# Two-layer transformer trunk with mixed attention, cross-attention and gated feed-forward

A Trainium2 kernel in Tile, and a series of changes to it. Each change is traced through the code, then its result is given.

The kernel carries eight [128, 256] tiles of `h` through two layers, each made of `mixer`, `cross` and `ffn`, and ends with a scaled final norm. Weight blocks stream from DRAM through `wraw` and `wsp`, where each is split into a rounded F32R part and a remainder, and `proj` accumulates three matmuls per slice of a block in one PSUM bank. `Stats` gathers sums of squares in three `sq` slots, and `finish` turns them into the norm factors `r` and `rb` with matmuls against `ones` and a diagonal built from `ident`. Constants live in the tiles `const` and `small`, while short-lived values rotate through tagged slots such as the 22 of `gh` and `gl`. The tile framework records every access and places the waits for read after write, write after read and write after write, across engines and DMAs.

## The inputs

The reference program's inputs, by name, type and shape:

~~~text
x: float32 [1, 256, 1024]
mem: float32 [1, 256, 1024]
positions: int32 [1, 256]
norm_mix_g: float32 [2, 1024]
norm_xa_g: float32 [2, 1024]
norm_mem_g: float32 [2, 1024]
norm_ffn_g: float32 [2, 1024]
ab_w_in: float32 [1, 1024, 3072]
ab_w_out: float32 [1, 1024, 1024]
fox_w_in: float32 [1, 1024, 3088]
fox_b_f: float32 [1, 16]
fox_w_out: float32 [1, 1024, 1024]
xa_w_q: float32 [2, 1024, 256]
xa_w_kv: float32 [2, 1024, 512]
xa_w_out: float32 [2, 256, 1024]
ffn_w_up: float32 [2, 1024, 5632]
ffn_conv_w: float32 [2, 3, 5632]
ffn_conv_b: float32 [2, 5632]
ffn_w_down: float32 [2, 2816, 1024]
final_norm_g: float32 [1024]
~~~

## The kernel

This version passes the check below.

~~~python
from contextlib import ExitStack
import numpy as np
import concourse.bass as bass
import concourse.tile as tile
from concourse import mybir
from concourse._compat import with_exitstack
F32 = mybir.dt.float32
F32R = mybir.dt.float32r
BF16 = mybir.dt.bfloat16
I32 = mybir.dt.int32
AF = mybir.ActivationFunctionType
ALU = mybir.AluOpType
AX = mybir.AxisListType
P = 128
T = 256
D = 1024
KD = D // P
DH = 64
DFF = 2816
KF = DFF // P
BLK = 1024
EPS = 1e-6
SCALE = DH ** -0.5
MASKED = -1e30
G_MIX, G_XA, G_MEM, G_FFN, G_FIN = 0, 16, 32, 48, 64
C_CONV = 72
C_BF = C_CONV + 2 * 4 * 2 * KF
C_FREQ = C_BF + 1
N_SMALL = C_FREQ + 1
K_ID, K_TRI, K_NONE, K_ONE, K_ROT, K_MASK = 0, 128, 256, 384, 512, 640
N_CONST = 640 + 384
DOWN = ((0, 8), (8, 15), (15, 22))
TWO_PI = 6.283185307179586
MAGIC = 12582912.0
def _pieces():
    rest, out = TWO_PI, []
    for bits in (8, 8, 8, 24):
        e = int(np.floor(np.log2(rest)))
        q = 2.0 ** (e - bits + 1)
        c = float(np.floor(rest / q) * q)
        out.append(c)
        rest -= c
    return out
class Block:
    def __init__(self, hi, lo):
        self.hi = hi
        self.lo = lo
@with_exitstack
def trunk(ctx: ExitStack, tc: tile.TileContext, a: dict, out: bass.AP):
    nc = tc.nc
    pool = lambda name, bufs=1, **kw: ctx.enter_context(tc.tile_pool(name=name, bufs=bufs, **kw))
    cst = pool("cst")
    wraw = pool("wraw", 7)
    wsp = pool("wsp", 5)
    act = pool("act", 1)
    tmp = pool("tmp", 2)
    psA = pool("psA", 3, space=bass.MemoryType.PSUM)
    psS = pool("psS", 2, space=bass.MemoryType.PSUM)
    psT = pool("psT", 2, space=bass.MemoryType.PSUM)
    psM = pool("psM", 1, space=bass.MemoryType.PSUM)
    def bank(pl, tag, width=512):
        return pl.tile([P, 512], F32, tag=tag, name=tag)[:, :width]
    def block(src, cols=BLK):
        raw = wraw.tile([P, BLK], F32, tag="raw", name="raw")
        hi = wsp.tile([P, BLK], F32R, tag="whi", name="whi")
        lo = wsp.tile([P, BLK], F32R, tag="wlo", name="wlo")
        s = slice(0, cols)
        nc.sync.dma_start(raw[:, s], src)
        nc.scalar.activation(hi[:, s], raw[:, s], AF.Copy)
        nc.vector.tensor_sub(lo[:, s], raw[:, s], hi[:, s].bitcast(F32))
        return Block(hi, lo)
    xT = [act.tile([P, T], F32, tag=f"h{k}", name=f"h{k}") for k in range(KD)]
    for k in range(KD):
        nc.sync.dma_start(xT[k], a["x"][:, k * T:(k + 1) * T])
    small = cst.tile([P, N_SMALL], F32, name="small")
    nc.sync.dma_start(small, a["small"])
    const = cst.tile([P, N_CONST], F32, name="const")
    ident = const[:, K_ID:K_ID + P]
    tri = const[:, K_TRI:K_TRI + P]
    negones = const[:, K_NONE:K_NONE + P]
    ones = const[:, K_ONE:K_ONE + P]
    rot = const[:, K_ROT:K_ROT + P]
    cmask = const[:, K_MASK:K_MASK + 384]
    half = cst.tile([P, 2], F32, name="half")
    nc.gpsimd.memset(half, -0.5)
    def col(c):
        return small[:, c:c + 1]
    def split_ps(ps, hi, lo):
        nc.scalar.activation(hi, ps, AF.Copy)
        nc.vector.tensor_sub(lo, ps, hi.bitcast(F32))
    def split_scaled(src, g, hi, lo):
        nc.scalar.activation(hi, src, AF.Copy, scale=g)
        nc.vector.scalar_tensor_tensor(lo, src, g, hi.bitcast(F32), op0=ALU.mult, op1=ALU.subtract)
    class Stats:
        def __init__(self):
            self.acc = None
            self.n = 0
        def add(self, h):
            sq = tmp.tile([P, T], F32, tag="sq", name="sq", bufs=3)
            nc.scalar.activation(sq, h, AF.Square)
            self.n += 1
            if self.n == KD:
                self.last = sq
            elif self.acc is None:
                self.acc = sq
            else:
                nc.gpsimd.tensor_tensor(sq, sq, self.acc, op=ALU.add)
                self.acc = sq
        def finish(self, row=True, keep=""):
            ps = bank(psM, "misc")
            for t in range(2):
                s = slice(t * P, (t + 1) * P)
                nc.tensor.matmul(ps[:, 2 * t:2 * t + 1], self.acc[:, s], ones[:, 0:1], start=True, stop=False)
                nc.tensor.matmul(ps[:, 2 * t:2 * t + 1], self.last[:, s], ones[:, 0:1], start=False, stop=True)
            ms = tmp.tile([P, 2], F32, tag="ms", name="ms")
            nc.vector.tensor_scalar(ms, ps[:, 0:4:2], 1.0 / D, EPS, op0=ALU.mult, op1=ALU.add)
            r = act.tile([P, 2], F32, tag="rcol" + keep, name="rcol", bufs=1 if keep else 2)
            nc.gpsimd.tensor_tensor(r, ms, half, op=ALU.pow)
            dg = tmp.tile([P, T], F32, tag="diag", name="diag", bufs=1)
            for t in range(2):
                nc.vector.tensor_scalar(dg[:, t * P:(t + 1) * P], ident, r[:, t:t + 1], None, op0=ALU.mult)
            pb = bank(psM, "misc")
            nc.tensor.matmul(pb[:, :T], ones, dg, start=True, stop=True)
            rb = act.tile([P, T], F32, tag="rrow" + keep, name="rrow", bufs=1 if keep else 2)
            nc.scalar.copy(rb, pb[:, :T])
            return r, rb
    def normed(h, g0, tag, stats=None):
        hs, ls = [], []
        for k in range(KD):
            hi = act.tile([P, T], F32R, tag=tag + "h", name=tag + "h", bufs=NB[tag])
            lo = act.tile([P, T], F32R, tag=tag + "l", name=tag + "l", bufs=NB[tag])
            split_scaled(h[k], col(g0 + k), hi, lo)
            hs.append(hi)
            ls.append(lo)
        return hs, ls
    NB = {"x": 8, "g": 22}
    def proj(b, off, xs, k0=0, ps=None, first=True, last=True, m=P):
        xh, xl = xs
        ps = bank(psA, "acc", T) if ps is None else ps
        n = len(xh)
        for k in range(n):
            s = slice(off + k * m, off + k * m + m)
            nc.tensor.matmul(ps[:m], b.hi[:, s], xh[k], start=first and k == 0, stop=False)
            nc.tensor.matmul(ps[:m], b.hi[:, s], xl[k], start=False, stop=False)
            nc.tensor.matmul(ps[:m], b.lo[:, s], xh[k], start=False, stop=last and k == n - 1)
        return ps
    def proj_nat(bs, xs, t):
        xh, xl = xs
        ps = bank(psA, "acc", T)
        s = slice(t * P, (t + 1) * P)
        for k in range(KD):
            b = bs[k // 4]
            w = slice((k % 4) * T, (k % 4 + 1) * T)
            nc.tensor.matmul(ps, xh[k][:, s], b.hi[:, w], start=k == 0, stop=False)
            nc.tensor.matmul(ps, xh[k][:, s], b.lo[:, w], start=False, stop=False)
            nc.tensor.matmul(ps, xl[k][:, s], b.hi[:, w], start=False, stop=k == KD - 1)
        return ps
    def head_out(po, hb, v, vc, pt):
        nc.tensor.matmul(po[hb:hb + DH, 0:T], v[0][:, vc:vc + DH], pt[:, 0:T], start=True, stop=False)
        nc.tensor.matmul(po[hb:hb + DH, P:T], v[1][:, vc:vc + DH], pt[:, T:T + P], start=False, stop=True)
    def pair_split(po):
        oh = act.tile([P, T], F32R, tag="gh", name="oh", bufs=NB["g"])
        ol = act.tile([P, T], F32R, tag="gl", name="ol", bufs=NB["g"])
        split_ps(po, oh, ol)
        return oh, ol
    def stick_scores(q, k, hb):
        h = slice(hb, hb + DH)
        z = bank(psS, "sc", 384)
        nc.tensor.matmul(z[:, 0:T], k[h, 0:P], q[h, 0:T], start=True, stop=True)
        nc.tensor.matmul(z[:, T:384], k[h, P:T], q[h, P:T], start=False, stop=True, skip_group_check=True)
        e = tmp.tile([P, 384], F32, tag="s1", name="s1")
        nc.scalar.activation(e, z, AF.Abs)
        nc.scalar.activation(e, e, AF.Exp, scale=-1.0)
        nc.scalar.activation(e, e, AF.Ln, bias=1.0)
        sp = tmp.tile([P, 384], F32, tag="s2", name="s2")
        nc.vector.scalar_tensor_tensor(sp, z, 0.0, e, op0=ALU.max, op1=ALU.add)
        for c in (0, T):
            nc.gpsimd.affine_select(sp[:, c:c + P], sp[:, c:c + P], [[1, P]], ALU.is_gt, 0.0,
                                    base=0, channel_multiplier=-1)
        acc = dict(start=False, stop=True, skip_group_check=True)
        nc.tensor.matmul(z[:, 0:T], tri, sp[:, 0:T], **acc)
        nc.tensor.matmul(z[:, T:384], tri, sp[:, T:384], **acc)
        nc.tensor.matmul(z[:, P:T], negones, sp[:, T:384], **acc)
        pt = tmp.tile([P, 384], F32, tag="pt", name="pt", bufs=3)
        nc.scalar.activation(pt, z, AF.Exp)
        for c in (0, T):
            nc.gpsimd.affine_select(pt[:, c:c + P], pt[:, c:c + P], [[1, P]], ALU.is_gt, 0.0,
                                    base=0, channel_multiplier=-1)
        return pt
    def soft_scores(q, k, hb, decay=None):
        h = slice(hb, hb + DH)
        s = bank(psS, "sc", 384)
        for c, qs, n in ((P, slice(P, T), T), (0, slice(0, P), P)):
            d = s[:, c:c + n]
            nc.tensor.matmul(d, q[h, qs], k[h, 0:n], start=c > 0, stop=decay is None, skip_group_check=True)
            if decay is not None:
                nc.tensor.matmul(d, decay[0][:, qs], decay[1][:, 0:n], start=False, stop=True, skip_group_check=True)
        p = tmp.tile([P, 384], F32, tag="s1", name="s1")
        mx = tmp.tile([P, 2], F32, tag="mx", name="mx")
        sm = tmp.tile([P, 2], F32, tag="sm", name="sm")
        cut = (slice(0, P), slice(P, 384))
        for i, c in enumerate(cut):
            nc.vector.tensor_tensor_reduce(p[:, c], s[:, c], cmask[:, c], 1.0, -3.0e38, op0=ALU.add, op1=ALU.max,
                                           accum_out=mx[:, i:i + 1])
        nc.vector.tensor_scalar(mx, mx, -1.0, None, op0=ALU.mult)
        for i, c in enumerate(cut):
            nc.scalar.activation(p[:, c], p[:, c], AF.Exp, bias=mx[:, i:i + 1], accum_out=sm[:, i:i + 1])
        nc.vector.reciprocal(sm, sm)
        for i, c in enumerate(cut):
            nc.vector.tensor_scalar(p[:, c], p[:, c], sm[:, i:i + 1], None, op0=ALU.mult)
        ps = bank(psT, "tr", 384)
        for c in (0, P, T):
            nc.tensor.transpose(ps[:, c:c + P], p[:, c:c + P], ident)
        pt = tmp.tile([P, 384], F32, tag="pt", name="pt", bufs=3)
        nc.scalar.copy(pt, ps)
        return pt
    def rope_tables():
        pi = act.tile([P, T], I32, tag="gh", name="ropei", bufs=NB["g"])
        nc.sync.dma_start(pi, a["positions"].partition_broadcast(P))
        f = lambda n: act.tile([P, T], F32, tag="gh", name=n, bufs=NB["g"])
        ang, kk, kh, kp = f("ra"), f("rk"), f("rh"), f("rp")
        eng = nc.gpsimd
        eng.tensor_copy(ang, pi)
        eng.tensor_scalar(ang, ang, col(C_FREQ), None, op0=ALU.mult)
        c = _pieces()
        def reduce(parts):
            eng.tensor_scalar(kk, ang, 1.0 / TWO_PI, MAGIC, op0=ALU.mult, op1=ALU.add)
            eng.tensor_scalar(kk, kk, -MAGIC, None, op0=ALU.add)
            if parts:
                eng.tensor_scalar(kh, kk, MAGIC * 2048.0, -MAGIC * 2048.0, op0=ALU.add, op1=ALU.add)
                eng.tensor_tensor(kk, kk, kh, op=ALU.subtract)
            for i, ci in enumerate(c):
                for n in (kh, kk) if parts else (kk,):
                    eng.tensor_scalar(kp, n, ci, None, op0=ALU.mult)
                    eng.tensor_tensor(ang, ang, kp, op=ALU.subtract)
        reduce(True)
        reduce(False)
        pi_f = float(np.nextafter(np.float32(np.pi), np.float32(0)))
        eng.tensor_scalar(ang, ang, pi_f, -pi_f, op0=ALU.min, op1=ALU.max)
        sin = cst.tile([P, T], F32, name="sin")
        cos = cst.tile([P, T], F32, name="cos")
        nc.scalar.activation(sin, ang, AF.Sin)
        nc.scalar.activation(cos, ang, AF.Sin, scale=0.5)
        eng.tensor_tensor(cos, cos, cos, op=ALU.mult)
        eng.tensor_scalar(cos, cos, -2.0, 1.0, op0=ALU.mult, op1=ALU.add)
        return sin, cos
    def rope(x, sin, cos):
        ps = bank(psM, "misc", T)
        nc.tensor.matmul(ps, rot, x, start=True, stop=True)
        t = tmp.tile([P, T], F32, tag="rt", name="rt")
        nc.vector.tensor_mul(t, ps, sin)
        nc.gpsimd.tensor_tensor(x, x, cos, op=ALU.mult)
        nc.vector.tensor_add(x, x, t)
    def decay_rows(xs, rb):
        b = block(a["fox_f"], 8 * 16)
        ps = proj(b, 0, xs, m=16)
        f = lambda n: act.tile([P, T], F32, tag="gh", name=n, bufs=NB["g"])[:16]
        fb = lambda n: act.tile([P, 2 * T], BF16, tag="gl", name=n, bufs=NB["g"])[:16, :T]
        x, e, u, w = f("fx"), f("fe"), f("fu"), f("fw")
        nc.vector.tensor_mul(x, ps[:16], rb[:16])
        nc.vector.tensor_scalar(x, x, small[:16, C_BF:C_BF + 1], None, op0=ALU.add)
        nc.scalar.activation(e, x, AF.Abs)
        nc.scalar.activation(e, e, AF.Exp, scale=-1.0)
        nc.vector.tensor_scalar(u, e, 1.0, None, op0=ALU.add)
        nc.scalar.activation(w, u, AF.Ln)
        nc.vector.scalar_tensor_tensor(u, u, -1.0, e, op0=ALU.add, op1=ALU.subtract)
        nc.vector.tensor_sub(w, w, u)
        nc.vector.scalar_tensor_tensor(x, x, 0.0, w, op0=ALU.min, op1=ALU.subtract)
        one = f("fone")
        nc.vector.memset(one, 1.0)
        c = f("fc")
        nc.vector.tensor_tensor_scan(c, one, x, 0.0, op0=ALU.mult, op1=ALU.add)
        parts = []
        for i in range(3):
            p = fb(f"fp{i}")
            nc.vector.tensor_copy(p, c)
            if i < 2:
                nc.vector.tensor_sub(c, c, p)
            n = fb(f"fn{i}")
            nc.vector.tensor_scalar(n, p, -1.0, None, op0=ALU.mult)
            parts.append((p, n))
        ct = tmp.tile([P, 4, T], BF16, tag="ct", name="ct", bufs=1)
        cs = tmp.tile([P, 4, T], BF16, tag="cs", name="cs", bufs=1)
        nc.gpsimd.memset(ct, 1.0)
        nc.gpsimd.memset(cs, 1.0)
        for i, (p, n) in enumerate(parts):
            for g in range(4):
                nc.sync.dma_start(ct[32 * g + i:32 * g + i + 1], p[4 * g:4 * g + 4])
                nc.sync.dma_start(cs[32 * g + 3 + i:32 * g + 4 + i], n[4 * g:4 * g + 4])
        return lambda h: (ct[32 * (h // 4):32 * (h // 4) + 6, h % 4], cs[32 * (h // 4):32 * (h // 4) + 6, h % 4])
    def residual(h, j, ps, stats):
        nc.vector.tensor_add(h[j], ps, h[j])
        stats.add(h[j])
    def qkv_pair(w, xs, rb):
        res = []
        for i, nm in enumerate(("q", "k")):
            ps = proj(block(w[i]), 0, xs)
            x = tmp.tile([P, T], F32, tag=nm, name=nm, bufs=3)
            if nm == "q":
                nc.vector.scalar_tensor_tensor(x, ps, SCALE, rb, op0=ALU.mult, op1=ALU.mult)
            else:
                nc.vector.tensor_mul(x, ps, rb)
            res.append(x)
        return res
    def values(w, xs, rc, tag, bufs):
        v = []
        b = [block(w[0]), block(w[1])]
        for t in range(2):
            ps = proj_nat(b, xs, t)
            x = tmp.tile([P, T], F32, tag=tag, name=tag, bufs=bufs)
            nc.scalar.activation(x, ps, AF.Copy, scale=rc[:, t:t + 1])
            v.append(x)
        return v
    def mixer(h, stats, g0, w, w_out, layer, filler):
        xs = normed(h, g0, "x")
        r, rb = stats.finish()
        oh, ol = [], []
        if layer == 0:
            sincos = rope_tables()
        else:
            decay = decay_rows(xs, rb)
        for g in range(4):
            qk = [qkv_pair(w[6 * g:6 * g + 2], xs, rb)]
            v = values(w[6 * g + 2:6 * g + 4], xs, r, "v", 4)
            qk.append(qkv_pair(w[6 * g + 4:6 * g + 6], xs, rb))
            for pr in range(2):
                q, k = qk[pr]
                if layer == 0 and g >= 2:
                    rope(q, *sincos)
                    rope(k, *sincos)
                po = bank(psA, "acc", T)
                for hh in range(2):
                    if layer == 0 and g < 2:
                        pt = stick_scores(q, k, hh * DH)
                    elif layer == 0:
                        pt = soft_scores(q, k, hh * DH)
                    else:
                        pt = soft_scores(q, k, hh * DH, decay(4 * g + 2 * pr + hh))
                    head_out(po, hh * DH, v, (2 * pr + hh) * DH, pt)
                a_, b_ = pair_split(po)
                oh.append(a_)
                ol.append(b_)
        res = filler()
        st = Stats()
        for j in range(KD):
            residual(h, j, proj(block(w_out[j]), 0, (oh, ol)), st)
        return st, res
    def mem_keys(layer):
        xs = normed(memT, G_MEM + 8 * layer, "g")
        ks = []
        for i in range(2):
            ps = proj(block(a["xa_k"][layer, i]), 0, xs)
            x = tmp.tile([P, T], F32, tag="mk", name="mk", bufs=2)
            nc.vector.tensor_mul(x, ps, rbm)
            ks.append(x)
        return xs, ks
    def cross(h, stats, layer, memory):
        xs = normed(h, G_XA + 8 * layer, "x")
        r, rb = stats.finish()
        ms, ks = memory
        qs = []
        for i in range(2):
            ps = proj(block(a["xa_q"][layer, i]), 0, xs)
            x = tmp.tile([P, T], F32, tag="mq", name="mq", bufs=2)
            nc.vector.scalar_tensor_tensor(x, ps, SCALE, rb, op0=ALU.mult, op1=ALU.mult)
            qs.append(x)
        probs = []
        vals = None
        for hh in range(4):
            q, k, hb = qs[hh // 2], ks[hh // 2], (hh % 2) * DH
            hs = slice(hb, hb + DH)
            s = bank(psS, "sc")
            for t in range(2):
                nc.tensor.matmul(s[:, t * T:(t + 1) * T], q[hs, t * P:(t + 1) * P], k[hs], start=t == 0, stop=True,
                                 skip_group_check=True)
            mx = tmp.tile([P, 2], F32, tag="mx", name="mx")
            sm = tmp.tile([P, 2], F32, tag="sm", name="sm")
            nc.vector.tensor_reduce(mx, s.rearrange("p (t m) -> p t m", t=2), AX.X, ALU.max, negate=True)
            p = tmp.tile([P, 512], F32, tag="wide", name="xp", bufs=6)
            for t in range(2):
                c = slice(t * T, (t + 1) * T)
                nc.scalar.activation(p[:, c], s[:, c], AF.Exp, bias=mx[:, t:t + 1], accum_out=sm[:, t:t + 1])
            nc.vector.reciprocal(sm, sm)
            for t in range(2):
                c = slice(t * T, (t + 1) * T)
                nc.vector.tensor_scalar(p[:, c], p[:, c], sm[:, t:t + 1], None, op0=ALU.mult)
            ps = bank(psT, "tr")
            for t in range(2):
                for m in range(2):
                    nc.tensor.transpose(ps[:, m * T + t * P:m * T + (t + 1) * P],
                                        p[:, t * T + m * P:t * T + (m + 1) * P], ident)
            pt = tmp.tile([P, 512], F32, tag="wide", name="xpt", bufs=6)
            nc.scalar.copy(pt, ps)
            probs.append(pt)
        vals = values(a["xa_v"][layer], ms, rm, "mv", 2)
        oh, ol = [], []
        for pr in range(2):
            po = bank(psA, "acc", T)
            for hh in range(2):
                hb = hh * DH
                vc = (2 * pr + hh) * DH
                for m in range(2):
                    nc.tensor.matmul(po[hb:hb + DH], vals[m][:, vc:vc + DH],
                                     probs[2 * pr + hh][:, m * T:(m + 1) * T], start=m == 0, stop=m == 1)
            a_, b_ = pair_split(po)
            oh.append(a_)
            ol.append(b_)
        st = Stats()
        for j in range(KD):
            if j % 4 == 0:
                b = block(a["xa_o"][layer, j // 4])
            residual(h, j, proj(b, (j % 4) * 2 * P, (oh, ol)), st)
        return st
    def ffn(h, stats, layer):
        xs = normed(h, G_FFN + 8 * layer, "x")
        r, rb = stats.finish(row=True)
        gh, gl = [], []
        base = C_CONV + layer * 4 * 2 * KF
        for f in range(KF):
            u = tmp.tile([P, 2 * T], F32, tag="wide", name="u", bufs=6)
            c = tmp.tile([P, 2 * T], F32, tag="wide", name="c", bufs=6)
            for i in range(2):
                j = base + (i * KF + f) * 4
                o = i * T
                ps = proj(block(a["up"][layer, 2 * f + i]), 0, xs)
                nc.vector.tensor_mul(u[:, o:o + T], ps, rb)
                nc.scalar.activation(c[:, o:o + T], u[:, o:o + T], AF.Identity, scale=col(j + 2), bias=col(j + 3))
                for d in (1, 2):
                    nc.vector.scalar_tensor_tensor(c[:, o + d:o + T], u[:, o:o + T - d], col(j + 2 - d),
                                                   c[:, o + d:o + T], op0=ALU.mult, op1=ALU.add)
            gate, val = c[:, 0:T], c[:, T:2 * T]
            nc.scalar.activation(gate, gate, AF.Silu)
            nc.vector.tensor_mul(gate, gate, val)
            hi = act.tile([P, T], F32R, tag="gh", name="gh", bufs=NB["g"])
            lo = act.tile([P, T], F32R, tag="gl", name="gl", bufs=NB["g"])
            split_ps(gate, hi, lo)
            gh.append(hi)
            gl.append(lo)
        st = Stats()
        for j in range(KD):
            ps = None
            for i, (k0, k1) in enumerate(DOWN):
                b = block(a["down"][layer, j, :, k0 * P:k1 * P], (k1 - k0) * P)
                ps = proj(b, 0, (gh[k0:k1], gl[k0:k1]), ps=ps, first=i == 0, last=k1 == KF)
            residual(h, j, ps, st)
        return st
    st = Stats()
    for k in range(KD):
        st.add(xT[k])
    nc.sync.dma_start(const, a["const"])
    memT = []
    for k in range(KD):
        memT.append(cst.tile([P, T], F32, name=f"mem{k}"))
    def load_memory():
        ms = Stats()
        for k in range(KD):
            nc.sync.dma_start(memT[k], a["mem"][:, k * T:(k + 1) * T])
            ms.add(memT[k])
        return ms.finish(keep="m")
    h = xT
    rm = rbm = None
    for layer in range(2):
        def filler():
            nonlocal rm, rbm
            if layer == 0:
                rm, rbm = load_memory()
            return mem_keys(layer)
        w_in, w_out = (a["ab_in"], a["ab_out"]) if layer == 0 else (a["fox_in"], a["fox_out"])
        st, memory = mixer(h, st, G_MIX + 8 * layer, w_in, w_out, layer, filler)
        st = cross(h, st, layer, memory)
        st = ffn(h, st, layer)
    r, rb = st.finish()
    for k in range(KD):
        o = tmp.tile([P, 2 * T], F32, tag="wide", name="out", bufs=6)[:, :T]
        nc.vector.scalar_tensor_tensor(o, h[k], col(G_FIN + k), rb, op0=ALU.mult, op1=ALU.mult)
        nc.sync.dma_start(out[k * P:(k + 1) * P, :], o)
def _layout(inp):
    c = np.ascontiguousarray
    def kt(w):
        return w.reshape(w.shape[0] // P, P, w.shape[1]).transpose(1, 0, 2)
    def tiles(w, js):
        k = kt(w)
        return np.concatenate([k[:, :, j * P:(j + 1) * P].reshape(P, -1) for j in js], axis=1)
    def qkv(w):
        k = kt(w)
        out = []
        for g in range(4):
            out += [tiles(w, [j]) for j in (2 * g, KD + 2 * g)]
            out += [k[:, i:i + 4, 2 * D + g * T:2 * D + (g + 1) * T].reshape(P, -1) for i in (0, 4)]
            out += [tiles(w, [j]) for j in (2 * g + 1, KD + 2 * g + 1)]
        return c(np.stack(out))
    d = {}
    d["x"] = c(kt(inp["x"][0].T).reshape(P, -1))
    d["mem"] = c(kt(inp["mem"][0].T).reshape(P, -1))
    d["positions"] = c(inp["positions"][0])
    d["ab_in"] = qkv(inp["ab_w_in"][0])
    fox = inp["fox_w_in"][0]
    d["fox_in"] = qkv(fox[:, :3 * D])
    d["fox_f"] = c(kt(fox[:, 3 * D:]).reshape(P, -1))
    for n, w in (("ab_out", inp["ab_w_out"][0]), ("fox_out", inp["fox_w_out"][0])):
        d[n] = c(np.stack([tiles(w, [j]) for j in range(KD)]))
    st = lambda f, ws: c(np.stack([np.stack(f(w)) for w in ws]))
    d["xa_q"] = st(lambda w: [tiles(w, [j]) for j in range(2)], inp["xa_w_q"])
    d["xa_k"] = st(lambda w: [tiles(w, [j]) for j in range(2)], inp["xa_w_kv"])
    d["xa_v"] = st(lambda w: [kt(w[:, T:])[:, i:i + 4].reshape(P, -1) for i in (0, 4)], inp["xa_w_kv"])
    d["xa_o"] = st(lambda w: [tiles(w, range(i, i + 4)) for i in (0, 4)], inp["xa_w_out"])
    d["up"] = st(lambda w: [tiles(w, [i * KF + f]) for f in range(KF) for i in range(2)], inp["ffn_w_up"])
    d["down"] = st(lambda w: [tiles(w, [j]) for j in range(KD)], inp["ffn_w_down"])
    small = np.zeros((P, N_SMALL), np.float32)
    vec = lambda v: v.reshape(-1, P).T
    for base, n in ((G_MIX, "norm_mix_g"), (G_XA, "norm_xa_g"), (G_MEM, "norm_mem_g"), (G_FFN, "norm_ffn_g")):
        for l in range(2):
            small[:, base + 8 * l:base + 8 * l + 8] = vec(inp[n][l])
    small[:, G_FIN:G_FIN + 8] = vec(inp["final_norm_g"])
    for l in range(2):
        for i in range(4):
            v = inp["ffn_conv_w"][l, i] if i < 3 else inp["ffn_conv_b"][l]
            small[:, C_CONV + l * 8 * KF + i:C_CONV + (l + 1) * 8 * KF:4] = vec(v)
    small[:16, C_BF] = inp["fox_b_f"][0]
    freq = (10000.0 ** (-np.arange(DH // 2) / (DH // 2))).astype(np.float32)
    small[:, C_FREQ] = np.tile(freq, 4)
    d["small"] = small
    const = np.zeros((P, N_CONST), np.float32)
    i = np.arange(P)
    const[:, K_ID:K_ID + P] = np.eye(P)
    const[:, K_TRI:K_TRI + P] = np.where(i[:, None] >= i[None, :], -1.0, 0.0)
    const[:, K_NONE:K_NONE + P] = -1.0
    const[:, K_ONE:K_ONE + P] = 1.0
    for m in range(P):
        if m % DH < DH // 2:
            const[m + DH // 2, K_ROT + m] = -1.0
        else:
            const[m - DH // 2, K_ROT + m] = 1.0
    diag = np.where(i[:, None] >= i[None, :], 0.0, MASKED)
    const[:, K_MASK:K_MASK + P] = diag
    const[:, K_MASK + T:K_MASK + 384] = diag
    d["const"] = const
    return d
def kernel(**inputs):
    import concourse.bacc as bacc
    from concourse.bass_utils import run_bass_kernel_spmd
    inp = {k: np.asarray(v) for k, v in inputs.items()}
    arrays = _layout(inp)
    nc = bacc.Bacc("TRN2", target_bir_lowering=False, num_devices=1)
    aps = {n: nc.dram_tensor(n, v.shape, mybir.dt.from_np(v.dtype), kind="ExternalInput").ap()
           for n, v in arrays.items()}
    out = nc.dram_tensor("out", (D, T), F32, kind="ExternalOutput").ap()
    with tile.TileContext(nc) as tc:
        trunk(tc, aps, out)
    r = run_bass_kernel_spmd(nc, [arrays], core_ids=[0])
    return np.ascontiguousarray(r.results[0]["out"].T).reshape(1, T, D)
~~~

## The check

Each version is built for the chip and then run in the instruction-level simulator with its race detector on. The run must end, and the outputs must be finite and agree with the reference within bounds. A version can fail by a data race (a PSUM bank conflict among them), a semaphore race, a deadlock, NaN or inf, wrong values, a read of memory that it has not written, or a refusal by the build. The simulator fills memory that was never written with NaN and refuses most reads of bytes that still belong to an earlier tile. Tile gives a tile its slot at its first write; tiles of one tag take their slots in the order in which the code first writes them, while other ready work may be reordered; a deadlock over slots is found when the kernel is built.

## Change 1, to the kernel above

~~~diff
--- before.py
+++ after.py
@@ -27,7 +27,7 @@
 C_BF = C_CONV + 2 * 4 * 2 * KF
 C_FREQ = C_BF + 1
 N_SMALL = C_FREQ + 1
-K_ID, K_TRI, K_NONE, K_ONE, K_ROT, K_MASK = 0, 128, 256, 384, 512, 640
+K_ID, K_ONE, K_TRI, K_NONE, K_ROT, K_MASK = 0, 128, 256, 384, 512, 640
 N_CONST = 640 + 384
 DOWN = ((0, 8), (8, 15), (15, 22))
 TWO_PI = 6.283185307179586
@@ -70,11 +70,12 @@
         nc.vector.tensor_sub(lo[:, s], raw[:, s], hi[:, s].bitcast(F32))
         return Block(hi, lo)
     xT = [act.tile([P, T], F32, tag=f"h{k}", name=f"h{k}") for k in range(KD)]
+    small = cst.tile([P, N_SMALL], F32, name="small")
+    nc.scalar.dma_start(small[:, :C_CONV], a["small"][:, :C_CONV])
     for k in range(KD):
         nc.sync.dma_start(xT[k], a["x"][:, k * T:(k + 1) * T])
-    small = cst.tile([P, N_SMALL], F32, name="small")
-    nc.sync.dma_start(small, a["small"])
     const = cst.tile([P, N_CONST], F32, name="const")
+    nc.sync.dma_start(const[:, :T], a["const"][:, :T])
     ident = const[:, K_ID:K_ID + P]
     tri = const[:, K_TRI:K_TRI + P]
     negones = const[:, K_NONE:K_NONE + P]
@@ -95,7 +96,7 @@
         def __init__(self):
             self.acc = None
             self.n = 0
-        def add(self, h):
+        def add(self, h, eng=nc.gpsimd):
             sq = tmp.tile([P, T], F32, tag="sq", name="sq", bufs=3)
             nc.scalar.activation(sq, h, AF.Square)
             self.n += 1
@@ -315,12 +316,17 @@
         xs = normed(h, g0, "x")
         r, rb = stats.finish()
         oh, ol = [], []
-        if layer == 0:
-            sincos = rope_tables()
-        else:
+        if layer == 1:
             decay = decay_rows(xs, rb)
         for g in range(4):
+            if layer == 0 and g == 1:
+                sincos = rope_tables()
+                nc.scalar.preload_act_table_set("natural_log_exp_and_others")
             qk = [qkv_pair(w[6 * g:6 * g + 2], xs, rb)]
+            if layer == 0 and g == 0:
+                nc.sync.dma_start(const[:, T:], a["const"][:, T:])
+                nc.sync.dma_start(small[:, C_CONV:], a["small"][:, C_CONV:])
+                nc.scalar.preload_act_table_set("natural_log_exp_and_others")
             v = values(w[6 * g + 2:6 * g + 4], xs, r, "v", 4)
             qk.append(qkv_pair(w[6 * g + 4:6 * g + 6], xs, rb))
             for pr in range(2):
@@ -446,8 +452,7 @@
         return st
     st = Stats()
     for k in range(KD):
-        st.add(xT[k])
-    nc.sync.dma_start(const, a["const"])
+        st.add(xT[k], nc.vector)
     memT = []
     for k in range(KD):
         memT.append(cst.tile([P, T], F32, name=f"mem{k}"))
~~~

The change reorders the `const` columns, splits the loads of `small` and `const` into early and later parts, moves `rope_tables()` to `g == 1`, preloads activation tables and gives `Stats.add` an `eng` argument. Two things are to be checked: whether every column of `const` and `small` is loaded before its first read, and whether tag `gh` has slots for `rope_tables` after group 0's `oh` tiles.

The early transfers write `small[:, :C_CONV]`, columns 0–71, and `const[:, :T]`, columns 0–255. `normed(h, g0, "x")` reads `small` columns 0–7, and the first `stats.finish()` reads `ident` at 0–127 and `ones` at 128–255. Group 0 then writes `const` 256–1023 and `small` 72–425. That stands before `stick_scores` reads `tri` and `negones`, before `rope_tables()` reads column `C_FREQ` = 425, and before groups 2 and 3 read `rot` and `cmask`. `_layout` fills `const` by the same `K_` names. Each read is traced after the write of its columns and waits for it.

Tag `gh` has 22 slots. Group 0 writes 2 `oh` tiles, `rope_tables` 5, groups 1 to 3 write 6 and `mem_keys` 8. These 21 tiles need no released slot, and `sincos` is set at `g == 1`, ahead of its use at `g >= 2`.

The Trainium skill, "ScalarE: Activation LUTs", says a back-end pass loads a table before every activation that needs one, so results do not hang on the preloads.

Verdict: it passes the check.

Result: the version passed the check.

## Change 2, on top of change 1

~~~diff
--- before.py
+++ after.py
@@ -105,7 +105,7 @@
             elif self.acc is None:
                 self.acc = sq
             else:
-                nc.gpsimd.tensor_tensor(sq, sq, self.acc, op=ALU.add)
+                eng.tensor_tensor(sq, sq, self.acc, op=ALU.add)
                 self.acc = sq
         def finish(self, row=True, keep=""):
             ps = bank(psM, "misc")
@@ -324,7 +324,7 @@
                 nc.scalar.preload_act_table_set("natural_log_exp_and_others")
             qk = [qkv_pair(w[6 * g:6 * g + 2], xs, rb)]
             if layer == 0 and g == 0:
-                nc.sync.dma_start(const[:, T:], a["const"][:, T:])
+                nc.sync.dma_start(const, a["const"])
                 nc.sync.dma_start(small[:, C_CONV:], a["small"][:, C_CONV:])
                 nc.scalar.preload_act_table_set("natural_log_exp_and_others")
             v = values(w[6 * g + 2:6 * g + 4], xs, r, "v", 4)
~~~

The change makes `Stats.add` issue its running sum on the engine passed as `eng`, and makes the transfer in group 0 of layer 0 load all of `const` instead of `const[:, T:]`. Two things are to be checked: whether the second write of `const[:, :T]` is ordered against the reads of `ident` and `ones`, and whether the `sq` sums on `nc.vector` stay ordered with the squares and matmuls that share their slots.

In `mixer`, `finish` reads `ones` in its matmuls and `ident` in the `tensor_scalar` that fills `dg`. Both are traced before `nc.sync.dma_start(const, a["const"])` in group 0. That transfer covers columns 0–1023 and overlaps those reads in 0–255, so the framework makes it wait for the tensor and vector reads, and for the early load. Later readers, the `finish` of `load_memory` and the transposes in `soft_scores`, wait for the transfer and find the same values, since the source is the same array.

Tag `sq` has 3 slots. The opening loop makes eight squares on ScalarE and six sums on `nc.vector`, for k = 1 to 6. Each sum waits for its square and for the square or sum held in `self.acc`. Square 0 is last read by the sum at k = 1, so the fourth square reuses a slot only after that read. Squares 6 and 7 become `self.acc` and `self.last`, and their slots free after the matmuls in `finish`, which is traced before the squares of `load_memory`. Every reuse is covered by a wait.

Verdict: it passes the check.

Result: the version passed the check.

## Change 3, on top of change 1

~~~diff
--- before.py
+++ after.py
@@ -105,7 +105,7 @@
             elif self.acc is None:
                 self.acc = sq
             else:
-                nc.gpsimd.tensor_tensor(sq, sq, self.acc, op=ALU.add)
+                eng.tensor_tensor(sq, sq, self.acc, op=ALU.add)
                 self.acc = sq
         def finish(self, row=True, keep=""):
             ps = bank(psM, "misc")
@@ -452,7 +452,8 @@
         return st
     st = Stats()
     for k in range(KD):
-        st.add(xT[k], nc.vector)
+        st.add(xT[k])
+    nc.sync.dma_start(const, a["const"])
     memT = []
     for k in range(KD):
         memT.append(cst.tile([P, T], F32, name=f"mem{k}"))
~~~

The change makes `Stats.add` use `eng`, lets the opening sums take its default `nc.gpsimd`, and adds a load of all of `const` after them, keeping both partial loads. Two things are to be checked: whether the overlapping writes of `const` are ordered against each other and its reads, and whether the default `eng` resolves to an engine that can form the `sq` sums.

Three transfers write `const` from the SP queue: `const[:, :T]` covers columns 0–255, `nc.sync.dma_start(const, a["const"])` after the opening sums covers 0–1023, and the one in group 0 covers 256–1023. The Trainium skill, "DMA: Bandwidth & Descriptors", says a shared queue does not order two writes, and that a wait on the first completion does. The framework sees the overlaps of first with second and second with third, and places that wait on each. The first `finish` reads `ident` and `ones`, columns 0–255, after the second transfer, and the third leaves those columns alone. `tri`, `negones`, `rot` and `cmask` are read after the third.

The default `eng=nc.gpsimd` is evaluated when the class body runs, below `nc = tc.nc`. The calls `st.add(xT[k])`, `ms.add(memT[k])` and `stats.add(h[j])` pass only a tile, so each sum runs on GpSimd. Both inputs and the output are `sq` tiles from `tmp`, an SBUF pool, which that engine can reach, and each sum waits for its ScalarE square.

Verdict: it passes the check.

Result: the version passed the check.

## Change 4, on top of change 3

~~~diff
--- before.py
+++ after.py
@@ -27,7 +27,7 @@
 C_BF = C_CONV + 2 * 4 * 2 * KF
 C_FREQ = C_BF + 1
 N_SMALL = C_FREQ + 1
-K_ID, K_ONE, K_TRI, K_NONE, K_ROT, K_MASK = 0, 128, 256, 384, 512, 640
+K_ID, K_TRI, K_NONE, K_ONE, K_ROT, K_MASK = 0, 128, 256, 384, 512, 640
 N_CONST = 640 + 384
 DOWN = ((0, 8), (8, 15), (15, 22))
 TWO_PI = 6.283185307179586
@@ -70,12 +70,11 @@
         nc.vector.tensor_sub(lo[:, s], raw[:, s], hi[:, s].bitcast(F32))
         return Block(hi, lo)
     xT = [act.tile([P, T], F32, tag=f"h{k}", name=f"h{k}") for k in range(KD)]
-    small = cst.tile([P, N_SMALL], F32, name="small")
-    nc.scalar.dma_start(small[:, :C_CONV], a["small"][:, :C_CONV])
     for k in range(KD):
         nc.sync.dma_start(xT[k], a["x"][:, k * T:(k + 1) * T])
+    small = cst.tile([P, N_SMALL], F32, name="small")
+    nc.sync.dma_start(small, a["small"])
     const = cst.tile([P, N_CONST], F32, name="const")
-    nc.sync.dma_start(const[:, :T], a["const"][:, :T])
     ident = const[:, K_ID:K_ID + P]
     tri = const[:, K_TRI:K_TRI + P]
     negones = const[:, K_NONE:K_NONE + P]
@@ -96,7 +95,7 @@
         def __init__(self):
             self.acc = None
             self.n = 0
-        def add(self, h, eng=nc.gpsimd):
+        def add(self, h):
             sq = tmp.tile([P, T], F32, tag="sq", name="sq", bufs=3)
             nc.scalar.activation(sq, h, AF.Square)
             self.n += 1
@@ -105,7 +104,7 @@
             elif self.acc is None:
                 self.acc = sq
             else:
-                eng.tensor_tensor(sq, sq, self.acc, op=ALU.add)
+                nc.gpsimd.tensor_tensor(sq, sq, self.acc, op=ALU.add)
                 self.acc = sq
         def finish(self, row=True, keep=""):
             ps = bank(psM, "misc")
@@ -324,7 +323,7 @@
                 nc.scalar.preload_act_table_set("natural_log_exp_and_others")
             qk = [qkv_pair(w[6 * g:6 * g + 2], xs, rb)]
             if layer == 0 and g == 0:
-                nc.sync.dma_start(const[:, T:], a["const"][:, T:])
+                nc.sync.dma_start(const, a["const"])
                 nc.sync.dma_start(small[:, C_CONV:], a["small"][:, C_CONV:])
                 nc.scalar.preload_act_table_set("natural_log_exp_and_others")
             v = values(w[6 * g + 2:6 * g + 4], xs, r, "v", 4)
~~~

The change restores the earlier column order, the single early load of `small` and the fixed `nc.gpsimd` sum, drops the first partial load of `const`, and loads all of `const` in group 0. Two things are to be checked: whether `ident` and `ones` are written before the first `finish` reads them, and whether the repeated loads of `const` and `small[:, C_CONV:]` are ordered against reads of those bytes.

With the restored order `ident` is `const` columns 0–127 and `ones` is 384–511. After the opening loop of `st.add(xT[k])`, the line `nc.sync.dma_start(const, a["const"])` writes all 1024 columns, and it stands above `for layer in range(2):`. `mixer` is called inside that loop, so its `stats.finish()` is traced after the transfer and waits for it. The opening squares and sums read only `xT` and `sq` tiles, and every call of `add` passes one tile, matching `add(self, h)`.

Group 0 writes `const` again. The earlier reads of `ones` by the matmuls and of `ident` by `dg` overlap that write, so it waits for them and for the first load. `stick_scores` reads `tri` and `negones` afterwards and waits for the second load. For `small`, the first load covers 0–425 and `normed` reads 0–7. The repeat covers 72–425, disjoint from those reads and ordered after the first load. `C_FREQ` = 425, `C_BF` = 424 and the convolution columns are read later in the trace. Both repeats copy the same source arrays.

Verdict: it passes the check.

Result: the version passed the check.

## Change 5, on top of change 2

~~~diff
--- before.py
+++ after.py
@@ -27,7 +27,7 @@
 C_BF = C_CONV + 2 * 4 * 2 * KF
 C_FREQ = C_BF + 1
 N_SMALL = C_FREQ + 1
-K_ID, K_ONE, K_TRI, K_NONE, K_ROT, K_MASK = 0, 128, 256, 384, 512, 640
+K_ID, K_TRI, K_NONE, K_ONE, K_ROT, K_MASK = 0, 128, 256, 384, 512, 640
 N_CONST = 640 + 384
 DOWN = ((0, 8), (8, 15), (15, 22))
 TWO_PI = 6.283185307179586
@@ -75,7 +75,6 @@
     for k in range(KD):
         nc.sync.dma_start(xT[k], a["x"][:, k * T:(k + 1) * T])
     const = cst.tile([P, N_CONST], F32, name="const")
-    nc.sync.dma_start(const[:, :T], a["const"][:, :T])
     ident = const[:, K_ID:K_ID + P]
     tri = const[:, K_TRI:K_TRI + P]
     negones = const[:, K_NONE:K_NONE + P]
~~~

The change restores the earlier order of the `const` columns and removes the early load of `const[:, :T]`, leaving the load of all of `const` in group 0 of layer 0. Two things are to be checked: whether each `K_` offset matches the columns that `_layout` fills, and whether `ident` and `ones` are written before the first `stats.finish()` in `mixer` reads them.

`_layout` fills `const` through `K_ID`, `K_TRI`, `K_NONE`, `K_ONE`, `K_ROT` and `K_MASK`, the same names the kernel slices with. The blocks start at 0, 128, 256, 384, 512 and 640, each 128 wide except the 384-wide mask, and end at 1024. The offsets agree.

`mixer` runs `normed`, then `r, rb = stats.finish()`, then the loop over `g`. In group 0 the first `qkv_pair` comes next, and only after it stands `nc.sync.dma_start(const, a["const"])`, the write of `const`. `finish` begins with a matmul whose operand is `ones[:, 0:1]`, that is `const[:, 384:385]`. `ident` comes second, because `dg` needs `r`, which needs `ms`, which needs that matmul.

The framework follows traced order: the matmul reads first, and the transfer overlapping it is held back as a write after a read. The first matmul of the first `finish` therefore takes its operand from bytes of `const` that hold no loaded value, and `r` and `rb` are computed from them.

Verdict: it reads memory that it has not written, or goes out of bounds.

Result: the version read memory that it had not written, or went out of bounds.

~~~text
RuntimeError: Attempt to read data for sbuf tensor const_100 (id: 15) accessed memory that's uninitialized
~~~

## Change 6, on top of change 2

~~~diff
--- before.py
+++ after.py
@@ -324,7 +324,7 @@
                 nc.scalar.preload_act_table_set("natural_log_exp_and_others")
             qk = [qkv_pair(w[6 * g:6 * g + 2], xs, rb)]
             if layer == 0 and g == 0:
-                nc.sync.dma_start(const, a["const"])
+                nc.sync.dma_start(const[:, T:], a["const"][:, T:])
                 nc.sync.dma_start(small[:, C_CONV:], a["small"][:, C_CONV:])
                 nc.scalar.preload_act_table_set("natural_log_exp_and_others")
             v = values(w[6 * g + 2:6 * g + 4], xs, r, "v", 4)
~~~

The change narrows the `const` transfer in group 0 of layer 0 from the whole tile to `const[:, T:]`, leaving `const[:, :T]` to the early load. Two things are to be checked: whether the two loads together cover every column of `const` that is read, and whether `tri` and `negones` are written before the first `stick_scores` reads them.

`T` is 256, so the early `nc.sync.dma_start(const[:, :T], a["const"][:, :T])` writes columns 0–255 and the transfer in group 0 writes 256–1023. Together they cover all `N_CONST` = 1024 columns with no overlap. With `K_ONE` = 128, `ident` and `ones` lie wholly in the first part, and the first `finish`, which is traced before the second transfer, reads only these two slices of `const`. `tri` at 256, `negones` at 384, `rot` at 512 and `cmask` at 640 lie wholly in the second. No slice straddles column 256, so each reader waits for the one transfer that writes it.

In group 0 the second transfer is traced after the first `qkv_pair`, which reads weight blocks, `xs` and `rb`. It is traced before `values` and before the `pr` loop, where `stick_scores` is called. Its matmuls with `tri` and `negones` therefore follow the write and carry a wait on its completion. `rot` and `cmask` are first read in group 2, later still. Every constant is in place when it is read.

Verdict: it passes the check.

Result: the version passed the check.
